# A change to a kernel

A Trainium2 kernel in raw Bass. Each change is traced through the code before it is run; then its result is given, and at the end why.

## The inputs

From the reference program:

~~~python
D_MODEL = 1024
BATCH = 1
SEQ = 256
DEPTH = 1
EPS = 1e-6
NEG_INF = -1e30
FORCE_BONUS = 1e4
NSA_HEADS = 8
NSA_KV_GROUPS = 2
NSA_HPG = NSA_HEADS // NSA_KV_GROUPS
NSA_HEAD_DIM = 64
CMP_BLOCK = 32
CMP_STRIDE = 16
CMP_HIDDEN = 128
SEL_BLOCK = 64
SEL_TOPK = 16
N_LOCAL_FORCED = 2
WINDOW = 512
SEL_Q_CHUNK = 64
Q_BLOCK = 128
MLA_HEADS = 8
MLA_Q_LORA = 256
MLA_KV_LORA = 128
MLA_NOPE_DIM = 64
MLA_ROPE_DIM = 32
MLA_V_DIM = 64
ROPE_THETA = 10000.0
PEER_HEADS = 8
PEER_N_KEYS = 128
PEER_N_EXPERTS = PEER_N_KEYS * PEER_N_KEYS
PEER_QUERY_DIM = 256
PEER_TOPK = 16
PEER_TOKEN_CHUNK = 256
NSA_Q_W = NSA_HEADS * NSA_HEAD_DIM
NSA_KV_W = NSA_KV_GROUPS * NSA_HEAD_DIM
NSA_GATE_W = 3 * NSA_HEADS
MLA_OUT_W = MLA_HEADS * MLA_V_DIM
IN_SPLITS = (NSA_Q_W, NSA_KV_W, NSA_KV_W, NSA_KV_W, NSA_KV_W, NSA_KV_W, NSA_KV_W, NSA_GATE_W,
             MLA_Q_LORA, MLA_KV_LORA, MLA_ROPE_DIM, D_MODEL, D_MODEL)
IN_WIDTH = sum(IN_SPLITS)
~~~

The reference program's inputs, by name, type and shape:

~~~text
x: float32 [1, 256, 1024]
positions: int32 [1, 256]
norm1_g: float32 [1, 1024]
w_in: float32 [1, 1024, 3768]
nsa_cmp_pos_k: float32 [1, 32, 64]
nsa_cmp_w1_k: float32 [1, 2048, 128]
nsa_cmp_w2_k: float32 [1, 128, 64]
nsa_cmp_pos_v: float32 [1, 32, 64]
nsa_cmp_w1_v: float32 [1, 2048, 128]
nsa_cmp_w2_v: float32 [1, 128, 64]
mla_q_norm_g: float32 [1, 256]
mla_kv_norm_g: float32 [1, 128]
mla_w_uq: float32 [1, 256, 768]
mla_w_ukv: float32 [1, 128, 1024]
w_branch_nsa: float32 [1, 512, 1024]
w_branch_mla: float32 [1, 512, 1024]
w_out: float32 [1, 1024, 1024]
norm2_g: float32 [1, 1024]
peer_w_query: float32 [1, 1024, 2048]
peer_sub_keys_1: float32 [1, 128, 128]
peer_sub_keys_2: float32 [1, 128, 128]
peer_expert_down: float32 [1, 16384, 1024]
peer_expert_up: float32 [1, 16384, 1024]
norm_f_g: float32 [1024]
~~~

## The kernel

This version passes the check below. Parts that the changes do not touch are left out, as marked.

~~~python
from contextlib import ExitStack
import numpy as np
import concourse.bass as bass
from concourse import mybir
F32 = mybir.dt.float32
U32 = mybir.dt.uint32
I32 = mybir.dt.int32
ALU = mybir.AluOpType
ACT = mybir.ActivationFunctionType
AXX = mybir.AxisListType.X
P = 128
DM = 1024
TOK = 256
NT = TOK // P
KC = DM // P
HD = 64
NH = 8
NCMP = TOK // 16
ROPE = 32
QKW = HD + ROPE
# ... lines 21 to 24 left out
LOWEST = -3e38
# ... lines 26 to 28 left out
SLOTS = TOP
STEPS = 2 * NH
LAST = STEPS - 1
# ... lines 32 to 41 left out
CHUNKS = [(C_CQ, MLA_W), (C_KCMP, 512), (C_KWIN, 280), (0, 512)] + [(C_GN + 512 * c, 512) for c in range(4)]
CHUNK_UNITS = (2, 7, 10, 14, 16, 18, 20, 22)
class Steps:
    def __init__(self, eng, sem):
        self.eng, self.sem, self.n, self.turn = eng, sem, 0, 0
# ... lines 47 to 55 left out
def bc(ap, dims):
    return bass.AP(ap.tensor, ap.offset, [list(ap.ap[0])] + [list(d) for d in dims])
# ... lines 58 to 66 left out
def block_program(nc, a, out):
    ctx = ExitStack()
    with ctx:
        def sb(name, words, dt=F32):
            return ctx.enter_context(nc.sbuf_tensor(name, [P, words], dt))
        def sem(name):
            return ctx.enter_context(nc.semaphore(name))
        region_q = sb("region_q", 16384)
        region_w = sb("region_w", 16384)
# ... lines 76 to 89 left out
        banks = [ctx.enter_context(nc.psum_tensor(f"bank{i}", [P, 512], F32)) for i in range(4)]
# ... lines 91 to 93 left out
        def view(t, at, *dims):
            n = int(np.prod(dims))
            v = t[:, at:at + n]
            if len(dims) == 2:
                return v.rearrange("p (a b) -> p a b", a=dims[0])
            if len(dims) == 3:
                return v.rearrange("p (a b c) -> p a b c", a=dims[0], b=dims[1])
            return v
        xs = view(x_sb, 0, 2, 1024)
        gt = view(gates, 0, 2, 2048)
        xTv = view(xT, 0, 8, 256)
        gfb = view(xT, 0, 1024)
        oTv = view(oT, 0, 8, 256)
        win = [view(region_q, 4096 * b, 4096) for b in range(2)]
        def chunk(c):
            return win[c % 2][:, 0:8 * CHUNKS[c][1]].rearrange("p (k n) -> p k n", k=KC)
        at = [8192]
        def in_q(*dims):
            v = view(region_q, at[0], *dims)
            at[0] += int(np.prod(dims))
            return v
        biasN = in_q(NH, 384)
# ... lines 116 to 123 left out
        assert at[0] <= 16384
        wq = view(region_q, 0, KC, 2048)
        wbn = view(region_w, 0, 4, 1024)
        wbm = view(region_w, 4096, 4, 1024)
        wo = view(region_w, 8192, KC, 1024)
        at[0] = 4096
        def in_w(*dims):
            v = view(region_w, at[0], *dims)
            at[0] += int(np.prod(dims))
            return v
        w_uqn = in_w(2, NH, HD)
        mlaT = in_w(3, 256)
        rope = in_w(2, 12, 32)
        w_uk = in_w(NH, HD)
        w_uq, w_ukv = view(region_w, 0, 2, NH * QKW), view(region_w, 2 * NH * QKW, NH, 2 * HD)
        w1 = [in_w(16, P) for _ in range(2)]
# ... lines 140 to 153 stand in the diff
        at[0] = 0
        def in_b(*dims):
            v = view(pool_bd, at[0], *dims)
            at[0] += int(np.prod(dims))
            return v
# ... lines 159 to 168 stand in the diff
        biasC = sb("biasC", 256)
        maskC = sb("maskC", 32)
        blkmask = sb("blkmask", 8)
        PTc = sb("PTc", 256)
        coef = sb("coef", 64)
        sums = sb("sums", 56)
        mxs = sb("mxs", 8)
        assert at[0] <= 6400, at[0]
        at[0] = 0
        q_tok = in_b(256)
        q_T = in_b(256)
        top_v = in_b(2, TOP)
        top_if = in_b(2, TOP)
        scrap = in_b(256)
        cand = in_b(256)
        scrap2 = in_b(256)
        hot = in_b(512)
        ts_v = in_b(TOP)
        ab_f = in_b(2, TOP)
        r12 = in_b(2, TOP)
        soft = [in_b(TOP) for _ in range(2)]
        hdn = [in_b(TOP) for _ in range(2)]
        gel = in_b(3, TOP)
        cof = [in_b(TOP) for _ in range(2)]
        diag = in_b(DIAGS, P)
        d_stat = in_b(16)
        assert at[0] <= 5376
        top_i = sb("top_i", 32, U32)
        pos_i = sb("pos_i", 16, U32)
        ab_i = sb("ab_i", 32, U32)
        chosen = [sb(f"chosen{b}", TOP, U32) for b in range(PICKS)]
        pos_i32 = sb("pos_i32", 2, I32)
        x_in = [sem(f"x_in{t}") for t in range(2)]
# ... lines 202 to 213 stand in the diff
        ssq = [sem(f"ssq_x{t}") for t in range(2)]
        xn_ready = sem("xn_ready")
        xt_mm, xt_cp = sem("xt_mm"), sem("xt_cp")
        a_mm, a_cp = sem("a_mm"), sem("a_cp")
        ssq_mla, mla_scaled = sem("ssq_mla"), sem("mla_scaled")
        mt_mm, mt_cp = sem("mt_mm"), sem("mt_cp")
        j_mm = sem("j_mm")
        j_act, j_dve = sem("j_act"), sem("j_dve")
        ang_ready, trig_ready = sem("ang_ready"), sem("trig_ready")
        roped = sem("roped")
        pe_mm, pe_cp = sem("pe_mm"), sem("pe_cp")
        blk_ready = sem("blk_ready")
# ... lines 226 to 229 left out
        s_mm, s_max, p_ready = sem("s_mm"), sem("s_max"), sem("p_ready")
# ... lines 231 to 242 left out
        dn_used, up_used = sem("dn_used"), sem("up_used")
        poly_ready, tanh_ready, cof_ready, diag_ready = (sem(n) for n in ("poly_ready", "tanh_ready", "cof_ready", "diag_ready"))
        xn_in = sem("xn_in")
        hy_ready, ssq3, out_ready, out_sem = sem("hy_ready"), sem("ssq3"), sem("out_ready"), sem("out_sem")
        half_used, hg_ready, out_act = sem("half_used"), sem("hg_ready"), sem("out_act")
        own_dve, own_act, own_pool = sem("own_dve"), sem("own_act"), sem("own_pool")
# ... lines 249 to 256 stand in the diff
            return min(GATE_MM, GATE_PRE + (GATE_MM - GATE_PRE) * (n + 1) // (len(UNITS) + 1))
        def gate_tanh(act, v):
            c, t = v // 2, v % 2
            act.wait_ge(a_mm, 14 + v + 1)
            act.activation(gt[:, t, 512 * c:512 * (c + 1)], banks[6 + v % 2][:, :], ACT.Tanh, scale=0.5).then_inc(a_cp, 1)
        def view_trig_in(v):
# ... lines 263 to 273 left out
        def tile_of(s):
            return s // NH
        def expert_bank(s, half):
            return 2 * tile_of(s) + half
        w_in = a["w_in"]
        tok_rows = [slice(t * P, (t + 1) * P) for t in range(2)]
# ... lines 280 to 288 left out
        cols = [slice(half * 512, (half + 1) * 512) for half in range(2)]
        def up_row(n, at=slice(0, DM)):
            low, slot, _ = up_place(n)
            return ring_dn[slot][:, at] if low else ring_up[:, slot, at]
# ... lines 293 to 295 left out
        block = ctx.enter_context(nc.Block())
        @block.sync
        def _(sp):
            def load_chunk(c):
                c0, n = CHUNKS[c]
                if c == 0:
# ... lines 302 to 309 stand in the diff
                pairs = chunk(c).rearrange("p k (j g c) -> p k j g c", j=4, g=2)
                for g in range(2):
                    for k in range(KC):
                        sp.dma_start(pairs[:, k, :, g, :], w_in[k * P:(k + 1) * P, 256 * g:256 * (g + 1)].rearrange(
                            "p (j c) -> p j c", j=4)).then_inc(win_q_in, 16)
            for t in range(2):
# ... lines 316 to 323 stand in the diff
                sp.dma_start(w2kd[:, c * HD:(c + 1) * HD], a["w2k"]).then_inc(cmp_w_in, 16)
            sp.dma_start(w2v, a["w2v"]).then_inc(cmp_w_in, 16)
            load_chunk(2)
            for v in range(2):
                sp.wait_ge(a_cp, 3 + v)
                for g in range(2):
                    rows = slice(g * HD, (g + 1) * HD)
                    sp.dma_start(kk[v][g][0:HD, :], kvc[v][rows, :]).then_inc(kk_in, 16)
                    sp.dma_start(kk[v][g][HD:P, 0:TOK - 1], kvc[v][rows, 1:TOK]).then_inc(kk_in, 16)
            load_chunk(3)
            for c in range(4, 8):
# ... lines 335 to 346 stand in the diff
            sp.dma_start(wq[:, :, 0:512], query_columns[:, :, 0:512]).then_inc(wq01_in, 16)
            sp.dma_start(wq[:, :, 512:2048], query_columns[:, :, 512:2048]).then_inc(wq_in, 16)
            sp.wait_ge(wo_mm, 4)
            sp.dma_start(gfb, a["norm_f_g"].rearrange("(o n) -> o n", o=1).broadcast_to([P, DM])).then_inc(gf_in, 16)
            sp.wait_ge(out_ready, 1)
            sp.dma_start(out[tok_rows[0], :], xs[:, 0, :]).then_inc(out_sem, 16)
            for half in range(2):
                sp.wait_ge((out_ready, out_act)[half], (2, 1)[half])
                sp.dma_start(out[tok_rows[1], cols[half]], out1(half)).then_inc(out_sem, 16)
            sp.wait_ge(out_sem, 48)
        @block.gpsimd
        def _(pool):
# ... lines 359 to 364 left out
            def rstd(dst, src, n):
                own.link(pool.tensor_scalar(out=dst, in0=src, scalar1=1.0 / n, scalar2=EPS, op0=ALU.mult, op1=ALU.add))
                return pool.tensor_tensor(out=dst, in0=dst, in1=stat[:, 63:64], op=ALU.pow)
# ... lines 368 to 389 left out
            for h in range(NH - 1, -1, -1):
                own.link(pool.tensor_scalar(out=biasN[:, h, :], in0=biasN[:, 0, :], scalar1=-(2.0 ** -(h + 1)), scalar2=None, op0=ALU.mult))
                for t in range(2):
                    span = biasN[:, h, t * P:t * P + (t + 1) * P]
                    pool.affine_select(out=span, in_=span, compare_op=ALU.is_ge, fill=NEG, base=t * P,
                                       pattern=[[-1, (t + 1) * P]], channel_multiplier=1).then_inc(mask_ready, 1)
                if h == 3:
                    for t in range(2):
# ... lines 398 to 403 stand in the diff
                own.link(pool.affine_select(out=span, in_=span, compare_op=ALU.is_ge, fill=0.0, base=t * P - 31,
                                            pattern=[[-16, 16]], channel_multiplier=1))
                own.link(pool.iota(biasC[:, t * P:t * P + 16], [[-16, 16]], base=t * P - 31, channel_multiplier=1,
                                   allow_small_or_imprecise_dtypes=True))
                for h in range(NH - 1, -1, -1):
                    span = biasC[:, t * P + h * 16:t * P + (h + 1) * 16]
# ... lines 410 to 428 left out
            def gather(row, arrived, table, k, s):
                pool.indirect_dma_start(
                    out=row, out_offset=None, in_=table,
                    in_offset=bass.IndirectOffsetOnAxis(ap=chosen[s % PICKS][:, k:k + 1], axis=0)).then_inc(arrived, 16)
# ... lines 433 to 486 left out
        def _(act):
            own = Steps(act, own_act)
            def copy(out_, in_, scale=1.0):
                return act.activation(out_, in_, ACT.Copy, scale=scale)
# ... lines 491 to 496 left out
            for n, name in enumerate(("sub_keys_1", "sub_keys_2")):
                act.dma_start(sk_in[:, n * P:(n + 1) * P], a[name]).then_inc(sk_sem, 16)
            for v, name in enumerate(("pos_k", "pos_v")):
                for half in range(2):
                    act.dma_start(pos_row[half * HD:(half + 1) * HD, v, :],
                                   a[name].rearrange("(l h) d -> h d l", h=2)[half], allow_slow_non_contiguous=True).then_inc(pos_in, 16)
            def a_unit(u, dst, cols=None, scale=1.0):
                act.wait_ge(a_mm, u + 1)
                w = cols or dst.shape[-1]
                return copy(dst, banks[6 + u % 2][:, 0:w], scale)
# ... lines 507 to 509 left out
            for t in range(2):
                act.activation(rope[:, t, 0:8, :], mla_tok[:, t, 0:256].rearrange("p (a b) -> p a b", a=8), ACT.Square,
                               accum_out=stat[:, 4 + 2 * t:5 + 2 * t]).then_inc(ssq_mla, 1)
                act.activation(rope[:, t, 8:12, :], mla_tok[:, t, 256:384].rearrange("p (a b) -> p a b", a=4), ACT.Square,
                               accum_out=stat[:, 5 + 2 * t:6 + 2 * t]).then_inc(ssq_mla, 1)
            a_unit(2, kvc[0]).then_inc(a_cp, 1)
            a_unit(3, kvc[1]).then_inc(a_cp, 1)
            a_unit(4, keyT[0]).then_inc(a_cp, 1)
            for t in range(2):
                a_unit(5 + t, val[0][:, t, :]).then_inc(a_cp, 1)
            a_unit(7, keyT[1]).then_inc(a_cp, 1)
            for t in range(2):
                a_unit(8 + t, val[1][:, t, :], P)
                act.activation(nsag[:, t * 24:(t + 1) * 24], banks[6 + (8 + t) % 2][:, P:P + 24], ACT.Tanh, scale=0.5).then_inc(a_cp, 1)
            act.wait_ge(ang_ready, 1)
            act.activation(trig[:, :, :, :], view_trig_in(ang), ACT.Sin).then_inc(trig_ready, 1)
# ... lines 526 to 544 stand in the diff
            act.wait_ge(kc_mm, 2)
            act.wait_ge(const_ready, 1)
            copy(kcT[0:HD, 0:16], banks[2][0:HD, 0:16])
            copy(kcT[HD:P, 16:32], banks[2][HD:P, 16:32]).then_inc(kc_cp, 1)
            for t in range(2):
                act.wait_ge(sc_max, t + 1)
# ... lines 551 to 553 left out
            for n, (kind, t, j) in enumerate(UNITS):
# ... lines 555 to 557 left out
                K = (t + 1) * P
                for e, h in enumerate(heads(kind, j)):
                    at_sum = (n // 4) * 8 + h
                    act.activation(P_sb[n % 2][:, e, 0:K], S_sb[n % 2][:, e, 0:K], ACT.Exp,
                                   bias=mxs[:, 4 * (n % 2) + 2 + e:4 * (n % 2) + 3 + e],
                                   accum_out=sums[:, at_sum:at_sum + 1]).then_inc(p_ready, 1)
                while KC * (done + 1) <= gate_upto(n - 1):
# ... lines 565 to 569 left out
            for b in range(4):
                act.wait_ge(ot_mm, b + 1)
                t, part = b % 2, b // 2
                copy(oTv[:, 4 * part:4 * part + 4, tok_rows[t]], banks[b][:, :].rearrange("p (a b) -> p a b", a=4)).then_inc(ot_cp, 1)
            def mergedT_copy(t):
                for half in range(2):
                    act.wait_ge(mg_mm, 2 * t + half + 1)
                    copy(xTv[:, 4 * half:4 * half + 4, tok_rows[t]],
# ... lines 578 to 583 left out
            def scaledT_copy(t):
                act.wait_ge(g2_in, 16)
                for half in range(2):
                    act.wait_ge(xt2_mm, 2 * t + half + 1)
                    for k in range(4):
                        last = copy(oTv[:, 4 * half + k, tok_rows[t]], banks[xt2_bank(t, half)][:, k * P:(k + 1) * P],
                                    g2c[:, 4 * half + k:4 * half + k + 1])
                    last.then_inc(xt2_cp, 1)
            def back_copy():
                for half in range(2):
                    act.wait_ge(back_mm, half + 1)
                    own.mark(copy(xn1[:, cols[half]], banks[xt2_bank(1, half)][:, :]))
            def fill_xn1():
                own.wait()
                act.wait_ge(dn_used, NH * SLOTS)
                for half in range(2):
                    copy(xn_ps[:, cols[half]], xn1[:, cols[half]]).then_inc(xn_in, 1)
            def first_query_copy():
                act.wait_ge(q_mm, 1)
                copy(q_T[:, 0:P], first_qT[0]).then_inc(qt_cp, 1)
            def query_copy(p):
                act.wait_ge(q_mm, p + 2)
                copy(q_tok, banks[6][:, 0:256]).then_inc(q_cp, 1)
            def queryT_copy(p):
                act.wait_ge(qt_mm, p)
                copy(q_T, banks[6][:, 256:512]).then_inc(qt_cp, 1)
            def softmax_exp(p):
                act.wait_ge(top_ready, p + 1)
                act.activation(soft[p % 2], ts_v, ACT.Exp, bias=d_stat[:, 0:1], scale=per_token(RSTD, tile_of(p)),
                               accum_out=d_stat[:, 1:2]).then_inc(exp_ready, 1)
            def gelu_tanh(s):
                act.wait_ge(poly_ready, s + 1)
                act.activation(gel[:, 1, :], gel[:, 0, :], ACT.Tanh, scale=per_token(GELU_S1, tile_of(s))).then_inc(tanh_ready, 1)
            def diagonal(k, s):
# ... lines 618 to 621 left out
                act.activation(diag[:, k, :], ident[:, :], ACT.Copy, scale=cof[s % 2][:, k:k + 1]).then_inc(diag_ready, 1)
# ... lines 623 to 633 left out
            for s in range(LAST):
                for k in range(SLOTS):
                    if s == NH - 4 and k == SLOTS - 1:
# ... lines 637 to 643 left out
                if s == NH + 1:
# ... lines 645 to 652 left out
                if s + 1 == NH - 1:
# ... lines 654 to 656 left out
            for nth, k in enumerate(HALVED):
# ... lines 658 to 664 left out
            copy(out1(1), out1(1), stat[:, 27:28]).then_inc(out_act, 1)
        @block.vector
        def _(dve):
            own = Steps(dve, own_dve)
            link = own.link
            for t in range(2):
                dve.wait_ge(x_in[t], 16)
                dve.tensor_tensor_reduce(out=gt[:, t, DM:DM + 512], in0=xs[:, t, 0:512], in1=xs[:, t, 0:512], scale=1.0, scalar=0.0,
# ... lines 673 to 678 left out
            for n in range(4):
                t, half = n // 2, n % 2
                dve.wait_ge(xt_mm, n + 1)
                dve.tensor_tensor(out=xTv[:, 4 * half:4 * half + 4, tok_rows[t]],
                                  in0=banks[xt_bank(t, half)][:, :].rearrange("p (a b) -> p a b", a=4),
                                  in1=bc(g1c[:, 4 * half:4 * half + 1], [[1, 4], [0, P]]), op=ALU.mult).then_inc(xt_cp, 1)
# ... lines 685 to 704 left out
            link(dve.tensor_scalar(out=ang[:, 1, :], in0=ang[:, 1, :], scalar1=magic, scalar2=None, op0=ALU.add))
            link(dve.tensor_scalar(out=ang[:, 1, :], in0=ang[:, 1, :], scalar1=magic, scalar2=None, op0=ALU.subtract))
            for c in (c1, c2, c3):
                link(dve.scalar_tensor_tensor(out=ang[:, 4, :], in0=ang[:, 1, :], scalar=-c, in1=ang[:, 4, :], op0=ALU.mult, op1=ALU.add))
            link(dve.tensor_scalar(out=ang[:, 3, :], in0=ang[:, 4, :], scalar1=float(np.pi / 2), scalar2=None, op0=ALU.add))
            link(dve.tensor_scalar(out=ang[:, 2, :], in0=ang[:, 3, :], scalar1=float(np.pi), scalar2=two_pi, op0=ALU.is_gt, op1=ALU.mult))
# ... lines 711 to 719 stand in the diff
                dve.tensor_tensor(out=mlaT[:, :, tok_rows[t]], in0=banks[2 + t][:, 0:384].rearrange("p (a b) -> p a b", a=3),
                                  in1=bc(gmc[:, 0:1], [[1, 3], [0, P]]), op=ALU.mult).then_inc(mt_cp, 1)
            dve.wait_ge(kk_in, 8 * 16)
            dve.wait_ge(mask_ready, 17)
            for v in range(2):
                for g in range(2):
                    dve.tensor_tensor(out=blk[v][:, :, 16 * g:16 * g + 15],
                                      in0=bc(kk[v][g][:, 0:1], [[2, 16], [16, 15]]),
                                      in1=bc(pos_row[:, v, 0:1], [[1, 16], [0, 15]]), op=ALU.add).then_inc(blk_ready, 1)
            dve.wait_ge(trig_ready, 1)
            dve.wait_ge(j_mm, 3)
            dve.wait_ge(ssq_mla, 4)
            for t in range(2):
                src = bc(mla_tok[:, t, 384:385], [[0, 4], [1, ROPE]])
# ... lines 734 to 736 left out
                dve.tensor_copy(rope[:, t, 8:12, :], src).then_inc(own_dve, 1)
# ... lines 738 to 740 left out
                cos = bc(trig[:, 0, t, 0:1], [[0, 12], [1, 16]])
                sin = bc(trig[:, 1, t, 0:1], [[0, 12], [1, 16]])
# ... lines 743 to 752 left out
                dve.engine_nop().then_inc(roped, 1)
            for t, b in enumerate((3, 0)):
# ... lines 755 to 764 left out
            dve.tensor_copy(hvrep.rearrange("p (g j n) -> p g j n", g=2, j=4),
                            bc(cmpw[:, 4, 32:33], [[16, 2], [0, 4], [1, 16]])).then_inc(hid_ready, 1)
            dve.wait_ge(kc_cp, 1)
            dve.tensor_tensor(out=VBD.rearrange("p (h d) -> p h d", h=NH), in0=bc(banks[2][:, 64:65], [[0, NH], [1, HD]]),
                              in1=bc(blkmask[:, 0:1], [[1, NH], [0, HD]]), op=ALU.mult).then_inc(vbd_ready, 1)
            dve.wait_ge(a_cp, 10)
            link(dve.tensor_scalar(out=nsag[:, :], in0=nsag[:, :], scalar1=0.5, scalar2=0.5, op0=ALU.mult, op1=ALU.add))
            def heads_scaled(dst, src, scal):
                return dve.tensor_tensor(out=dst.rearrange("p (h d) -> p h d", h=NH), in0=src.rearrange("p (h d) -> p h d", h=NH),
                                         in1=bc(scal, [[1, NH], [0, HD]]), op=ALU.mult)
            for t in range(2):
                sc = Sc[:, t * P:(t + 1) * P]
                sc3 = sc.rearrange("p (h n) -> p h n", h=NH)
# ... lines 778 to 780 left out
                dve.tensor_tensor(out=sc3, in0=sc3, in1=bc(coef[:, 32:33], [[1, NH], [0, 16]]), op=ALU.subtract).then_inc(sc_max, 1)
                dve.wait_ge(sc_max, t + 1)
            for t in range(2):
                sc3 = Sc[:, t * P:(t + 1) * P].rearrange("p (h n) -> p h n", h=NH)
                dve.wait_ge(sc_exp, t + 1)
                link(dve.tensor_tensor(out=sc3, in0=sc3, in1=bc(maskC[:, 16 * t:16 * t + 1], [[0, NH], [1, 16]]), op=ALU.mult))
# ... lines 787 to 799 left out
            def combine(gi):
                kind, t, _ = UNITS[4 * gi]
# ... lines 802 to 804 left out
                if kind == "mla":
                    heads_scaled(o_tmp if t == 0 else o_mla1[:, :], banks[4 + gi % 2][:, :], coef[:, 48:49]).then_inc(o_done, 1)
                    return
                which = 1 if kind == "sel" else 2
# ... lines 809 to 812 left out
            N = len(UNITS)
            for n in range(N + 3):
                if 2 <= n < N + 2:
                    m = n - 2
                    w = 2 * (UNITS[m][1] + 1) * P
# ... lines 818 to 821 left out
                if n < N:
                    kind, t, j = UNITS[n]
                    K = (t + 1) * P
                    dve.wait_ge(s_mm, n + 1)
                    if n >= 2:
                        dve.wait_ge(p_ready, 2 * (n - 1))
                    for e, h in enumerate(heads(kind, j)):
                        bias = maskM[:, t * P:t * P + K] if kind == "mla" else biasN[:, h, t * P:t * P + K]
                        m = 4 * (n % 2) + e
                        dve.tensor_tensor_reduce(out=S_sb[n % 2][:, e, 0:K], in0=banks[e][:, 0:K], in1=bias,
                                                 scale=1.0, scalar=LOWEST, op0=ALU.add, op1=ALU.max, accum_out=mxs[:, m:m + 1]).then_inc(own_dve, 1)
# ... lines 833 to 852 left out
            def scaledT_copy(half):
                dve.wait_ge(xt2_mm, half + 1)
                dve.tensor_tensor(out=oTv[:, 4 * half:4 * half + 4, tok_rows[0]],
                                  in0=banks[xt2_bank(0, half)][:, :].rearrange("p (a b) -> p a b", a=4),
                                  in1=bc(g2c[:, 4 * half:4 * half + 1], [[1, 4], [0, P]]), op=ALU.mult).then_inc(xt2_cp, 1)
# ... lines 858 to 866 left out
            def top16(*searches):
                for values, index, src, scratch in searches:
                    own.mark(dve.max(values[:, 0:8], src))
                yield
                own.wait()
                for values, index, src, scratch in searches:
                    own.mark(dve.match_replace(scratch, values[:, 0:8], src, LOWEST))
                for values, index, src, scratch in searches:
                    own.mark(dve.max_index(index[:, 0:8], values[:, 0:8], src))
                yield
                own.wait()
                for values, index, src, scratch in searches:
# ... lines 879 to 881 left out
                for values, index, src, scratch in searches:
# ... lines 883 to 889 left out
            def decode(p, ranks, shift):
# ... lines 891 to 901 left out
                own.mark(dve.tensor_tensor(out=hot4, in0=bc(ab_f[:, 0, ranks.start:ranks.start + 1], [[TOP, 2], [1, 8], [0, n]]),
                                           in1=bc(io16[:, 0:1], [[0, 2], [0, 8], [1, n]]), op=ALU.is_equal))
                yield
                own.wait()
                own.mark(dve.tensor_tensor(out=hot4, in0=hot4, in1=bc(top_if[:, 0, 0:1], [[TOP, 2], [0, 8], [1, n]]), op=ALU.mult))
# ... lines 907 to 914 left out
            def choose_by_eight(p):
                best, rest = slice(0, 8), slice(8, 16)
# ... lines 917 to 926 left out
                own.mark(dve.tensor_tensor(out=few.rearrange("p (a b) -> p a b", a=8), in0=bc(top_v[:, 0, 0:1], [[1, 8], [0, 8]]),
                                           in1=bc(top_v[:, 1, 0:1], [[0, 8], [1, 8]]), op=ALU.add))
# ... lines 929 to 952 left out
                own.mark(dve.tensor_tensor(out=cand.rearrange("p (a b) -> p a b", a=TOP), in0=bc(top_v[:, 0, 0:1], [[1, TOP], [0, TOP]]),
                                           in1=bc(top_v[:, 1, 0:1], [[0, TOP], [1, TOP]]), op=ALU.add))
# ... lines 955 to 969 left out
            def choose(p):
# ... lines 971 to 976 left out
                own.mark(dve.tensor_tensor(out=cand.rearrange("p (a b) -> p a b", a=TOP), in0=bc(top_v[:, 0, 0:1], [[1, TOP], [0, TOP]]),
                                           in1=bc(top_v[:, 1, 0:1], [[0, TOP], [1, TOP]]), op=ALU.add))
# ... lines 979 to 993 left out
                own.mark(dve.tensor_tensor(out=hot4, in0=bc(ab_f[:, 0, 0:1], [[TOP, 2], [1, TOP], [0, TOP]]),
                                           in1=bc(io16[:, 0:1], [[0, 2], [0, TOP], [1, TOP]]), op=ALU.is_equal))
# ... lines 996 to 998 left out
                own.mark(dve.tensor_tensor(out=hot4, in0=hot4, in1=bc(top_if[:, 0, 0:1], [[TOP, 2], [0, TOP], [1, TOP]]), op=ALU.mult))
# ... lines 1000 to 1016 left out
            def dot(k, s):
                dve.wait_ge(dn_in[k % RING], (2 * s + k // RING + 1) * 16)
                row = ring_dn[k % RING]
                dve.tensor_tensor_reduce(out=row, in0=xn_ps[:, :], in1=row, scale=1.0, scalar=0.0,
# ... lines 1021 to 1035 left out
            def add_row(k, at=slice(0, DM)):
                arrived, count = up_landed(LAST * SLOTS + k)
                dve.wait_ge(arrived, count)
                return dve.scalar_tensor_tensor(out=xs[:, 1, at], in0=up_row(LAST * SLOTS + k, at), scalar=cof[1][:, k:k + 1],
                                                in1=xs[:, 1, at], op0=ALU.mult, op1=ALU.add)
            def norm_f(t, at=slice(0, DM)):
                dve.scalar_tensor_tensor(out=xs[:, t, at], in0=xs[:, t, at], scalar=stat[:, 26 + t:27 + t], in1=gfb[:, at],
# ... lines 1043 to 1050 left out
            for s in range(STEPS):
                if tile_of(s) != tile_of(s - 1) or s == 0:
                    dve.wait_ge(xn_in, 2 * tile_of(s) + 2)
                for k in range(SLOTS):
# ... lines 1055 to 1081 left out
                    if s == NH + 1 and k == 8:
                        dve.wait_ge(up_used, NH * SLOTS)
# ... lines 1084 to 1087 left out
                    if s == NH + 4 and k == 8:
# ... lines 1089 to 1111 left out
        def _(pe):
            idn = ident[:, :]
            def mm(out_, lhsT, rhs, start=True, stop=True):
                return pe.matmul(out_, lhsT, rhs, start=start, stop=stop)
# ... lines 1116 to 1118 left out
            def running(n):
                for _ in range(n):
                    mm(banks[0][:, 0:P], idn, idn)
# ... lines 1122 to 1137 left out
            def transposed(w, rows):
                b = a_bank()
                for k in range(KC):
                    last = mm(b[:, 0:TOK], rows(w[:, k, :]), xTv[:, k, :], k == 0, k == KC - 1)
                return last.then_inc(a_mm, 1)
            def by_token(w, t, c0, n):
                b = a_bank()
                for k in range(KC):
# ... lines 1146 to 1152 stand in the diff
                    m = gate_done[0]
                    v, k = m // KC, m % KC
                    c, t = v // 2, v % 2
                    if k == 0:
                        if t == 0:
                            arrived(4 + c)
                        a_bank()
                    last = mm(banks[6 + v % 2][:, :], xTv[:, k, tok_rows[t]], chunk(4 + c)[:, k, :], k == 0, k == KC - 1)
                    if k == KC - 1:
                        last.then_inc(a_mm, 1)
                    gate_done[0] += 1
            for t in range(2):
                b = a_bank()
                for k in range(KC):
                    pe.wait_ge(xt_cp, 2 * t + k // 4 + 1)
                    if t == 0:
# ... lines 1169 to 1176 stand in the diff
            for t in range(2):
                pe.wait_ge(mla_scaled, 2 * t + 2)
                for b in range(3):
                    last = tr(banks[2 + t][:, b * P:(b + 1) * P], mla_tok[:, t, b * P:(b + 1) * P])
                last.then_inc(mt_mm, 1)
            arrived(2)
            transposed(chunk(2), lambda w: w[:, 0:P])
            for t in range(2):
                by_token(chunk(2), t, P, P + 24)
            pe.wait_ge(sk_sem, 32)
            pe.wait_ge(mt_cp, 2)
# ... lines 1188 to 1194 stand in the diff
                    for k in range(2):
                        last = mm(banks[b][:, e * 256:(e + 1) * 256], w_uqn[:, k, 2 * pr:2 * pr + 2, :].rearrange("p h c -> p (h c)"), mlaT[:, k, :], k == 0, k == 1)
                last.then_inc(j_mm, 1)
            for t in range(2):
                for k in range(2):
                    last = mm(banks[4][:, t * 256:(t + 1) * 256], mlaT[:, k, tok_rows[t]], w_uq[:, k, :].rearrange("p (h c) -> p h c", h=NH)[:, :, HD:QKW], k == 0, k == 1)
            last.then_inc(j_mm, 1)
            for n, b in enumerate((5, 2)):
                for e in range(2):
                    pr = 2 * n + e
                    last = mm(banks[b][:, e * 256:(e + 1) * 256], w_uk[:, 2 * pr:2 * pr + 2, :].rearrange("p h c -> p (h c)"), mlaT[:, 2, :])
                last.then_inc(j_mm, 1)
            for t, b in enumerate((3, 0)):
                if t == 1:
                    pe.wait_ge(j_act, 1)
                else:
                    pe.wait_ge(sk_cp, 1)
                mm(banks[b][:, :], mlaT[:, 2, tok_rows[t]], w_ukv[:, :, HD:2 * HD]).then_inc(j_mm, 1)
            pe.wait_ge(win_q_in, 16 * 2 * KC)
            for j in range(4):
                transposed(chunk(3), lambda w, j=j: w[:, j * P:(j + 1) * P])
            for t, b in enumerate((1, 4)):
                pe.wait_ge(roped, 2 if t else 1)
                if t == 0:
                    pe.wait_ge(j_act, 2)
# ... lines 1220 to 1222 left out
            pe.wait_ge(blk_ready, 4)
            pe.wait_ge(cmp_w_in, 80)
            pe.wait_ge(j_act, 3)
            for v in range(2):
                for l in range(16):
                    last = mm(banks[5][:, 32 * v:32 * v + 32], w1[v][:, l, :], blk[v][:, l, :], l == 0, l == 15)
# ... lines 1229 to 1233 left out
            pe.wait_ge(j_act, 4)
            mm(banks[2][:, 0:32], w2kd, cmpw[:, 4, 0:32]).then_inc(kc_mm, 1)
            mm(banks[2][:, 64:128], hvrep, w2v).then_inc(kc_mm, 1)
# ... lines 1237 to 1239 left out
            for t in range(2):
                if t == 1:
                    pe.wait_ge(pe_cp, 1)
                by_group = banks[t][:, 0:P].rearrange("p (g j n) -> p g j n", g=2, j=4)
                for j in range(4):
                    last = mm(by_group[:, :, j, :], qT[:, j, tok_rows[t]], kcT[:, :].rearrange("p (g n) -> p g n", g=2))
# ... lines 1246 to 1253 left out
            pe.wait_ge(pe_cp, 2)
            for t in range(2):
                pe.wait_ge(ptc_cp, t + 1)
                mm(banks[4 + t][:, :], PTc[:, t * P:(t + 1) * P], VBD).then_inc(oc_mm, 1)
            def scores(n):
                kind, t, j = UNITS[n]
                K = (t + 1) * P
                if n == 0:
# ... lines 1262 to 1278 stand in the diff
                pe.wait_ge(p_ready, 2 * n + 2)
                if n >= 2:
                    pe.wait_ge(pt_cp, n - 1)
                elif n == 1:
                    pe.wait_ge(ptc_cp, 2)
                for e in range(2):
                    for c in range(t + 1):
                        at_ = (e * (t + 1) + c) * P
                        last = tr(banks[2 + n % 2][:, at_:at_ + P], P_sb[n % 2][:, e, c * P:(c + 1) * P])
                last.then_inc(pt_mm, 1)
            def values(n):
                kind, t, j = UNITS[n]
# ... lines 1291 to 1297 left out
                for e, h in enumerate(heads(kind, j)):
                    for c in range(t + 1):
                        at_ = (e * (t + 1) + c) * P
                        if kind == "mla":
                            v = vml[:, c, h * HD:(h + 1) * HD]
                        else:
                            v = val[0 if kind == "sel" else 1][:, c, e * HD:(e + 1) * HD]
                        last = mm(banks[4 + gi % 2][:, h * HD:(h + 1) * HD], PT_sb[n % 2][:, at_:at_ + P], v, c == 0, c == t)
                last.then_inc(pv_mm, 1)
            def outputT(b):
                src = (o_nsa[0], o_nsa[1], o_tmp, o_mla1)[b]
                pe.wait_ge(o_done, b + 3)
                for k in range(4):
                    last = tr(banks[b][:, k * P:(k + 1) * P], src[:, k * P:(k + 1) * P])
                last.then_inc(ot_mm, 1)
            N = len(UNITS)
# ... lines 1314 to 1334 left out
            def branch_part(t, n, ks):
                part, half = n // 2, n % 2
                for k in ks:
                    last = mm(banks[y_bank(t, n)][:, :], oTv[:, 4 * part + k, tok_rows[t]],
# ... lines 1339 to 1349 left out
            def w_out_part(t, half, ks):
                pe.wait_ge(mg_cp, 2 * t + max(ks) // 4 + 1)
                for k in ks:
                    last = mm(banks[wo_bank(t, half)][:, :], xTv[:, k, tok_rows[t]], wo[:, k, half * 512:(half + 1) * 512], k == 0, k == KC - 1)
                if KC - 1 in ks:
# ... lines 1355 to 1362 left out
            def back(t, signal):
                pe.wait_ge(xt2_cp, 2 * t + 2)
                for half in range(2):
                    for k in range(4):
                        last = tr(banks[xt2_bank(t, half)][:, k * P:(k + 1) * P], oTv[:, 4 * half + k, tok_rows[t]])
                    last.then_inc(signal, 1)
            def first_query(d, half):
                pe.wait_ge(xt2_cp, half + 1)
                for k in range(4 * half, 4 * half + 4):
                    last = mm(first_qT[d], wq[:, k, d * P:(d + 1) * P], oTv[:, k, tok_rows[0]], k == 0, k == KC - 1)
                if half == 1:
                    last.then_inc(q_mm, 1)
            def query(p):
                t, head = tile_of(p), p % NH
# ... lines 1377 to 1380 left out
                for k in range(KC):
                    last = mm(banks[6][:, 0:256], oTv[:, k, tok_rows[t]], wq[:, k, head * 256:(head + 1) * 256], k == 0, k == KC - 1)
# ... lines 1383 to 1389 left out
            def key_scores(p):
# ... lines 1391 to 1393 left out
                for half in range(2):
                    last = mm(banks[7][:, half * P:(half + 1) * P], q_T[:, half * P:(half + 1) * P], skT[:, half * P:(half + 1) * P])
                last.then_inc(key_mm, 1)
            def weigh(k, s, start=False, stop=(), nth=None):
                pe.wait_ge(diag_ready, s * SLOTS + (k if nth is None else nth) + 1)
                n = s * SLOTS + k
                arrived, count = up_landed(n)
                pe.wait_ge(arrived, count)
                for half in range(2):
                    last = mm(banks[expert_bank(s, half)][:, :], diag[:, k, :], up_row(n, cols[half]), start, half in stop)
                last.then_inc(up_used, 1)
            def weigh_half(k, nth, stop):
                pe.wait_ge(diag_ready, LAST * SLOTS + nth + 1)
                n = LAST * SLOTS + k
                arrived, count = up_landed(n)
                pe.wait_ge(arrived, count)
                return mm(banks[expert_bank(LAST, 0)][:, :], diag[:, k, :], up_row(n, cols[0]), False, stop)
# ... lines 1411 to 1419 left out
            branch_part(0, 3, range(2))
            mergedT(0, 0)
            branch_part(0, 3, range(2, 4))
            pe.wait_ge(wo_in, 16)
            for half in range(2):
# ... lines 1425 to 1430 stand in the diff
            w_out_part(0, 1, range(6, 8))
            pe.wait_ge(wq01_in, 16)
            first_query(0, 0)
            hiddenT(0, 1)
            first_query(1, 0)
            first_query(0, 1)
# ... lines 1437 to 1457 left out
            def weigh_turn(t, k, s):
                pe.wait_ge(diag_ready, s * SLOTS + k + 1)
                pe.wait_ge(up_in[k % RING], (2 * s + k // RING + 1) * 16)
                for half in range(2):
                    last = mm(banks[2 * t + half][:, :], diag[:, k, :], ring_up[:, k % RING, cols[half]], False, False)
                last.then_inc(up_used, 1)
            def query_turn(t, head, p):
                pe.wait_ge(xt2_cp, 2 * t + 2)
                pe.wait_ge(q_cp, p - 1)
                for k in range(KC):
                    last = mm(banks[6][:, 0:256], oTv[:, k, tok_rows[t]], wq[:, k, bass.ds(head * 256, 256)], k == 0, k == KC - 1)
                last.then_inc(q_mm, 1)
            def step_turn(t, s, ask=None, ahead=0):
                for n in range(SLOTS):
# ... lines 1472 to 1474 left out
                    if ask is not None:
                        if k == 5:
                            query_turn(ask, s + 4 - NH * ask, s + 4)
# ... lines 1478 to 1500 left out
            with pe.Fori(4, NH) as i:
                step_turn(0, i, ask=1, ahead=-1)
            weigh(SLOTS - 1, NH - 1, stop=(0, 1))
            weigh(0, NH, start=True)
            with pe.Fori(NH, NH + 4) as i:
                step_turn(1, i, ask=1, ahead=1)
            with pe.Fori(NH + 4, LAST - 1) as i:
# ... lines 1508 to 1510 left out
            for nth, k in enumerate(WEIGHED):
                weigh(k, LAST, stop=(1,) if k == WEIGHED[-1] else (), nth=nth)
            for nth, k in enumerate(HALVED):
                last = weigh_half(k, len(WEIGHED) + nth, stop=k == HALVED[-1])
            last.then_inc(half_used, 1)
_NAMES = {"w_in": "w_in", "norm1_g": "norm1_g", "pos_k": "nsa_cmp_pos_k", "w1k": "nsa_cmp_w1_k", "w2k": "nsa_cmp_w2_k",
          "pos_v": "nsa_cmp_pos_v", "w1v": "nsa_cmp_w1_v", "w2v": "nsa_cmp_w2_v", "mla_q_norm_g": "mla_q_norm_g",
          "mla_kv_norm_g": "mla_kv_norm_g", "w_uq": "mla_w_uq", "w_ukv": "mla_w_ukv", "wb_nsa": "w_branch_nsa",
          "wb_mla": "w_branch_mla", "w_out": "w_out", "norm2_g": "norm2_g", "w_query": "peer_w_query",
          "sub_keys_1": "peer_sub_keys_1", "sub_keys_2": "peer_sub_keys_2", "expert_down": "peer_expert_down",
          "expert_up": "peer_expert_up", "norm_f_g": "norm_f_g", "x": "x", "positions": "positions"}
def kernel(**inputs):
# ... lines 1523 to 1526 left out
    for short, name in _NAMES.items():
# ... lines 1528 to 1531 left out
        args[short] = nc.dram_tensor(f"in_{short}", v.shape, mybir.dt.from_np(v.dtype), kind="ExternalInput").ap()
    out = nc.dram_tensor("out", (TOK, DM), F32, kind="ExternalOutput").ap()
# ... lines 1534 to 1536 left out
~~~

## The check

Each version is built for the chip and then run in the instruction-level simulator with its race detector on. The run must end, and the outputs must be finite and agree with the reference within bounds. A version can fail by a data race, a semaphore race, a deadlock, NaN or inf, wrong values, a read of memory that it has not written, or a refusal by the build. The simulator fills memory that was never written with NaN and refuses most reads of bytes that still belong to an earlier tile.

## Change 1, to the kernel above

~~~diff
--- before.py
+++ after.py
@@ -140,14 +140,17 @@
         kvc = [in_w(256) for _ in range(2)]
         kk = [[in_w(256) for _ in range(2)] for _ in range(2)]
         blk = [in_w(16, 32) for _ in range(2)]
+        assert at[0] <= 14336
+        km = view(region_w, 14336, 8, 256).rearrange("p (j e) n -> p j e n", e=2)
+        at[0] = 2 * NH * QKW + NH * 2 * HD
         mla_tok = in_w(2, MLA_W)
         ropt = [in_w(12, 16) for _ in range(2)]
         trig = in_w(2, 2, 16)
         ang = in_w(5, 32)
         pos_row = in_w(2, 16)
+        assert at[0] <= 4096
         w2kd, w2v, hvrep = sb("w2kd", P)[:, :], sb("w2v", HD)[:, :], sb("hvrep", P)[:, :]
         cmpw = view(sb("cmpw", 320), 0, 5, 64)
-        assert at[0] <= 16384
         ring_dn = [gates[:, 0:1024], gates[:, 1024:2048], dn_spare[:, :], view(pool_bd, 5376, 1024)]
         ring_dn += [view(region_w, 1024 * r, 1024) for r in range(4)]
         ring_up = view(region_w, 4096, RING, 1024)
@@ -159,10 +162,8 @@
         qT = in_b(4, 256)
         keyT = [in_b(256) for _ in range(2)]
         val = [in_b(2, P) for _ in range(2)]
-        qnT = in_b(4, 256)
-        knT = in_b(4, 256)
+        qm = in_b(8, 256).rearrange("p (j e) n -> p j e n", e=2)
         vml = in_b(2, 512)
-        peT = in_b(3, 256)
         VBD = in_b(512)
         nsag = sb("nsag", 48)
         kcT = sb("kcT", 32)
@@ -202,12 +203,14 @@
         win_in = [sem(f"win_in{b}") for b in range(2)]
         win_q_in = sem("win_q_in")
         win0_in = [sem(f"win0_in{k}") for k in range(KC)]
+        win1_in = [sem(f"win1_in{h}") for h in range(2)]
         g1_in = sem("g1_in")
         vec_in, mla_w_in, mla_w_packed, cmp_w_in, g2_in, sk_sem, pos_in = (sem(n) for n in (
             "vec_in", "mla_w_in", "mla_w_packed", "cmp_w_in", "g2_in", "sk_sem", "pos_in"))
         wbn_in, wbm_in, wo_in, wq_in, gf_in = (sem(n) for n in ("wbn_in", "wbm_in", "wo_in", "wq_in", "gf_in"))
         wq01_in = sem("wq01_in")
-        kk_in = sem("kk_in")
+        kk_in, wo_late_in = sem("kk_in"), sem("wo_late_in")
+        clear = sem("clear")
         id_ready, mask_ready, const_ready = sem("id_ready"), sem("mask_ready"), sem("const_ready")
         sk_mm, sk_cp = sem("sk_mm"), sem("sk_cp")
         rstd1, rstd_mla, rstd2, rstd3 = (sem(n) for n in ("rstd1", "rstd_mla", "rstd2", "rstd3"))
@@ -249,8 +252,7 @@
         UNITS = [(kind, t, j) for kind in ("sel", "win", "mla") for t in range(2) for j in range(4)]
         def heads(kind, j):
             return (2 * j, 2 * j + 1) if kind == "mla" else (j, 4 + j)
-        def rope_quad(h):
-            return 2 * (h % 2) + h // 2 % 2
+        HALVES = (slice(0, HD), slice(HD, P))
         GATE_MM = 4 * NT * KC
         GATE_HID, GATE_CMP, GATE_PRE = 11, 18, 20
         def gate_upto(n):
@@ -302,8 +304,12 @@
                     for k in range(KC):
                         sp.dma_start(chunk(0)[:, k, :], w_in[k * P:(k + 1) * P, c0:c0 + n]).then_inc(win0_in[k], 16)
                     return
-                if c >= 2:
-                    sp.wait_ge(a_mm, CHUNK_UNITS[c - 2])
+                if c == 1:
+                    for half in range(2):
+                        sp.dma_start(chunk(1)[:, :, 256 * half:256 * (half + 1)],
+                                     w_in[:, c0 + 256 * half:c0 + 256 * (half + 1)].rearrange("(k p) n -> p k n", p=P)).then_inc(win1_in[half], 16)
+                    return
+                sp.wait_ge(a_mm, CHUNK_UNITS[c - 2])
                 if c != 3:
                     sp.dma_start(chunk(c), w_in[:, c0:c0 + n].rearrange("(k p) n -> p k n", p=P)).then_inc(win_in[c % 2], 16)
                     return
@@ -316,8 +322,10 @@
                 sp.dma_start(xs[:, t, :], a["x"][tok_rows[t], :]).then_inc(x_in[t], 16)
             load_chunk(0)
             load_chunk(1)
+            sp.wait_ge(win0_in[KC - 1], 16)
             sp.dma_start(w_uq, a["w_uq"].rearrange("(k p) n -> p k n", p=P)).then_inc(mla_w_in, 16)
             sp.dma_start(w_ukv, a["w_ukv"].rearrange("p (h c) -> p h c", h=NH)).then_inc(mla_w_in, 16)
+            sp.wait_ge(win1_in[1], 16)
             for v, name in enumerate(("w1k", "w1v")):
                 sp.dma_start(w1[v], a[name].rearrange("(l p) n -> p l n", p=P)).then_inc(cmp_w_in, 16)
             for c in range(2):
@@ -335,12 +343,18 @@
                 load_chunk(c)
                 if c == 5:
                     sp.wait_ge(j_mm, 7)
+                    sp.wait_ge(blk_ready, 4)
+                    sp.wait_ge(roped, 2)
+                    sp.wait_ge(ssq_mla, 4)
                     sp.dma_start(wbn, a["wb_nsa"].rearrange("(k p) n -> p k n", p=P)).then_inc(wbn_in, 16)
             sp.wait_ge(pe_cp, 2)
             sp.wait_ge(vbd_ready, 1)
             sp.wait_ge(kc_cp, 1)
             sp.dma_start(wbm, a["wb_mla"].rearrange("(k p) n -> p k n", p=P)).then_inc(wbm_in, 16)
-            sp.dma_start(wo, a["w_out"].rearrange("(k p) n -> p k n", p=P)).then_inc(wo_in, 16)
+            out_rows = a["w_out"].rearrange("(k p) n -> p k n", p=P)
+            sp.dma_start(wo[:, 0:6, :], out_rows[:, 0:6, :]).then_inc(wo_in, 16)
+            sp.wait_ge(s_mm, len(UNITS))
+            sp.dma_start(wo[:, 6:8, :], out_rows[:, 6:8, :]).then_inc(wo_late_in, 16)
             sp.wait_ge(ot_cp, 4)
             sp.wait_ge(a_mm, CHUNK_UNITS[-1])
             query_columns = a["w_query"].rearrange("(k p) n -> p k n", p=P)
@@ -398,6 +412,8 @@
                         for part, width in enumerate((256, 128)):
                             pool.wait_ge(ssq_mla, 2 * t + part + 1)
                             rstd(stat[:, 8 + 2 * t + part:9 + 2 * t + part], stat[:, 4 + 2 * t + part:5 + 2 * t + part], width).then_inc(rstd_mla, 1)
+            pool.memset(qm, 0.0)
+            pool.memset(km, 0.0).then_inc(clear, 1)
             own.link(pool.memset(maskC[:, :], 1.0))
             for t in range(2):
                 span = maskC[:, t * 16:(t + 1) * 16]
@@ -526,19 +542,28 @@
             act.wait_ge(sk_mm, 1)
             copy(skT[:, :], banks[3][:, 0:256]).then_inc(sk_cp, 1)
             mla_scale = float(np.float32(QKW ** -0.5))
+            def by_rows(dst, b, n, scale=1.0):
+                pairs = banks[b][:, :].rearrange("p (a b) -> p a b", a=2)
+                for e, rows in enumerate(HALVES):
+                    last = copy(dst[rows, 2 * n:2 * n + 2, e, :], pairs[rows], scale)
+                last.then_inc(j_act, 1)
+            act.wait_ge(clear, 1)
             for b in range(2):
                 act.wait_ge(j_mm, b + 1)
-                copy(qnT[:, 2 * b:2 * b + 2, :], banks[b][:, :].rearrange("p (a b) -> p a b", a=2), mla_scale).then_inc(j_act, 1)
+                by_rows(qm, b, b, mla_scale)
             for n, b in enumerate((5, 2)):
                 act.wait_ge(j_mm, 4 + n)
-                copy(knT[:, 2 * n:2 * n + 2, :], banks[b][:, :].rearrange("p (a b) -> p a b", a=2)).then_inc(j_act, 1)
+                by_rows(km, b, n)
             for j in range(4):
                 a_unit(10 + j, qT[:, j, :], scale=HD ** -0.5).then_inc(a_cp, 1)
             for t, b in enumerate((1, 4)):
                 act.wait_ge(pe_mm, t + 1)
                 src = banks[b][:, 0:384].rearrange("p (a b) -> p a b", a=3)
-                copy(peT[:, 0:2, tok_rows[t]], src[:, 0:2, :], mla_scale)
-                copy(peT[:, 2, tok_rows[t]], src[:, 2, :]).then_inc(pe_cp, 1)
+                for quad in range(4):
+                    rows, e = slice(32 * quad, 32 * (quad + 1)), 1 - quad // 2
+                    copy(qm[rows, quad % 2::2, e, tok_rows[t]], src[rows, 0:2, :], mla_scale)
+                    last = copy(km[rows, quad % 2::2, e, tok_rows[t]], bc(src[rows, 2, 0:1], [[0, 2], [1, P]]))
+                last.then_inc(pe_cp, 1)
             act.wait_ge(hid_u, 1)
             act.activation(cmpw[:, 2, :], cmpw[:, 1, :], ACT.Tanh, scale=GELU_S).then_inc(hid_t, 1)
             gate_tanh(act, 0)
@@ -711,9 +736,12 @@
             link(dve.tensor_tensor(out=ang[:, 3, :], in0=ang[:, 3, :], in1=ang[:, 2, :], op=ALU.subtract))
             dve.tensor_scalar(out=ang[:, 3:5, :], in0=ang[:, 3:5, :], scalar1=3.1415925, scalar2=-3.1415925, op0=ALU.min, op1=ALU.max).then_inc(ang_ready, 1)
             dve.wait_ge(mla_w_in, 32)
-            for k in range(2):
-                dve.tensor_copy(w_uqn[:, k, :, :], w_uq[:, k, :].rearrange("p (h c) -> p h c", h=NH)[:, :, 0:HD]).then_inc(mla_w_packed, 1)
-            dve.tensor_copy(w_uk, w_ukv[:, :, 0:HD]).then_inc(mla_w_packed, 1)
+            for e in range(2):
+                for k in range(2):
+                    dve.tensor_copy(w_uqn[:, k, :, :].rearrange("p (j e) c -> p j e c", e=2)[:, :, 1 - e, :],
+                                    w_uq[:, k, :].rearrange("p (j e c) -> p j e c", e=2, c=QKW)[:, :, e, 0:HD]).then_inc(mla_w_packed, 1)
+                dve.tensor_copy(w_uk.rearrange("p (j e) c -> p j e c", e=2)[:, :, 1 - e, :],
+                                w_ukv.rearrange("p (j e) c -> p j e c", e=2)[:, :, e, 0:HD]).then_inc(mla_w_packed, 1)
             dve.wait_ge(vec_in, 32)
             for t in range(2):
                 dve.wait_ge(mt_mm, t + 1)
@@ -1146,7 +1174,7 @@
                     last = mm(b[:, 0:n], xTv[:, k, tok_rows[t]], w[:, k, c0:c0 + n], k == 0, k == KC - 1)
                 return last.then_inc(a_mm, 1)
             def arrived(c):
-                pe.wait_ge(win_in[c % 2], 16 * (c // 2 + (1 if c in (1, 3) else 0)))
+                pe.wait_ge(win_in[c % 2], 16 * (c // 2 - c % 2))
             gate_done = [0]
             def gate_step(upto):
                 while gate_done[0] < upto:
@@ -1169,8 +1197,9 @@
                         pe.wait_ge(win0_in[k], 16)
                     last = mm(b[:, 0:MLA_W], xTv[:, k, tok_rows[t]], chunk(0)[:, k, :], k == 0, k == KC - 1)
                 last.then_inc(a_mm, 1)
-            arrived(1)
             for b in range(3):
+                if b % 2 == 0:
+                    pe.wait_ge(win1_in[b // 2], 16)
                 transposed(chunk(1), lambda w, b=b: w[:, b * P:(b + 1) * P])
             for t in range(2):
                 by_token(chunk(1), t, 384, P)
@@ -1188,7 +1217,7 @@
             for n in range(2):
                 last = tr(banks[3][:, n * P:(n + 1) * P], sk_in[:, n * P:(n + 1) * P])
             last.then_inc(sk_mm, 1)
-            pe.wait_ge(mla_w_packed, 3)
+            pe.wait_ge(mla_w_packed, 6)
             for b in range(2):
                 for e in range(2):
                     pr = 2 * b + e
@@ -1262,17 +1291,12 @@
                     pe.wait_ge(sc_max, 2)
                 else:
                     pe.wait_ge(s_max, n)
-                rope_part = kind == "mla"
-                for e in range(2):
-                    rows = slice(e * HD, (e + 1) * HD)
-                    q_part, k_part = (qnT, knT[:, j, :]) if rope_part else (qT, keyT[0 if kind == "sel" else 1])
-                    last = mm(banks[e][:, 0:K], q_part[rows, j, tok_rows[t]], k_part[rows, 0:K], True, not rope_part)
-                if rope_part:
-                    for e, h in enumerate(heads(kind, j)):
-                        at_ = 32 * rope_quad(h)
-                        quad = slice(at_, at_ + 32)
-                        last = pe.matmul(banks[e][:, 0:K], peT[quad, h // 4, tok_rows[t]], peT[quad, 2, 0:K], start=False, stop=True,
-                                         tile_position=(at_, 0))
+                for e, rows in enumerate(HALVES):
+                    if kind == "mla":
+                        q_part, k_part = qm[:, j, 1 - e, tok_rows[t]], km[:, j, 1 - e, 0:K]
+                    else:
+                        q_part, k_part = qT[rows, j, tok_rows[t]], keyT[0 if kind == "sel" else 1][rows, 0:K]
+                    last = mm(banks[e][:, 0:K], q_part, k_part)
                 last.then_inc(s_mm, 1)
             def turn(n):
                 t = UNITS[n][1]
@@ -1425,6 +1449,7 @@
                 w_out_part(0, half, range(4))
                 if half == 0:
                     mergedT(0, 1)
+            pe.wait_ge(wo_late_in, 16)
             w_out_part(0, 0, range(4, 8))
             w_out_part(0, 1, range(4, 6))
             hiddenT(0, 0)
~~~

### Trace

1. The diff, in order.
 - region_w: `km` at 14336. `mla_tok`, `ropt`, `trig`, `ang`, `pos_row` move to words from 2560.
 - pool_bd: `qm` replaces `qnT`/`knT`; `peT` goes.
 - New semaphores `win1_in[2]`, `wo_late_in`, `clear`.
 - `rope_quad` goes, `HALVES` comes.
 - SP: chunk 1 in two halves, two pacing waits, three waits before `wbn`, and `wo` split 6+2.
 - Pool: two memsets.
 - ACT: `by_rows`, and per-quadrant rope copies.
 - DVE: packing swapped within pairs, 6 increments.
 - PE: `arrived`, `win1_in`, `mla_w_packed` 6, one MLA score matmul per head, a `wo_late_in` wait.

2. Space in region_w. From 4096: w_uqn 1024→5120, mlaT 768→5888, rope 768→6656, w_uk 512→7168, w1 4096→11264, kvc 512→11776, kk 1024→12800, blk 1024→13824. That is under 14336. `km` is 2048 words and ends at 16384. The low part starts at 1536+1024=2560: mla_tok 832→3392, ropt 384→3776, trig 64→3840, ang 160→4000, pos_row 32→4032. `assert at[0] <= 4096` holds, and `w_uq`/`w_ukv` end at 2560.

3. Space in pool_bd. qT 1024, keyT 512→1536, val 512→2048, qm 2048→4096, vml 1024→5120, VBD 512→5632. The limit is 6400. VBD now lies where peT was. Its readers are the `oc_mm` matmuls, which PE issues before any `scores`, so it is dead earlier than peT was. `qm` occupies exactly the old qnT/knT words.

4. Does the `wbn` load (words 0..4095) overwrite live data? Readers of w_uq/w_ukv: the DVE packing reaches PE through `mla_w_packed`. PE's matmuls are covered by `j_mm` 7 (2+1+2+2=7). mla_tok is read by the ACT squares (`ssq_mla` 4), by the PE transposes (before `j_mm`), and by the DVE rope copy (before `roped` 2). ang is read by the Sin, whose `trig_ready` DVE awaits before rope. trig and ropt are used before `roped`. pos_row is read by the blk adds, covered by `sp.wait_ge(blk_ready, 4)`. Every printed reader has a wait. The inner rope lines are left out, but `roped` already vouches for their results to PE.

5. Can those waits cycle? `blk_ready` needs `kk_in`, issued before chunk 3, and `mask_ready` 17. `roped` needs `j_mm` 3, `trig_ready` and `ssq_mla`. None needs `wbn` or chunks 6 and 7. The pacing waits on `win0_in[KC-1]` and `win1_in[1]` follow their own DMAs in SP's stream. No cycle arises.

6. Chunk arrival. PE waits `win1_in[0]` at b=0, whose half holds columns 0..255, so b=1 (128..255) is inside it. At b=2 it waits `win1_in[1]`, which covers 256..511 and the two `by_token` calls at 384. `arrived`: c=2 gives 16*(1-0)=16; c=4 32; c=6 48. On the odd semaphore chunk 1 no longer increments and chunk 3 uses `win_q_in`, so c=5 needs 16*(2-1)=16 and c=7 32. All match. Could two in-flight loads mix their engine increments? Chunk 4 is issued after `a_mm` 10, reached only once PE has consumed chunk 2. Chunk 7 follows `a_mm` 20, past chunk 5's gate units 14..17. The counts stay unambiguous.

7. Packing. For e=0,1 head 2j+e goes to slot 1-e, with three increments each, 6 in all, matching `pe.wait_ge(mla_w_packed, 6)`. The matmul for pair pr then gives the odd head in rows 0..63 and the even head in rows 64..127. `by_rows` puts rows 0..63 into slot 0 and rows 64..127 into slot 1. So slot 1 holds head 2j in its upper rows. Shapes are [64,2,256] on both sides. The pair indexes are 0,1 and 2,3 for n=0 and n=1.

8. Rope rows. The removed formula places head h in block h//4, quad 2*(h%2)+h//2%2, so quad q of block a holds head 4a+2*(q%2)+q//2. The new copy writes `quad % 2::2`, hence j=2a+q%2, slot 1-q//2, which is the slot for parity q//2. Quads 0 and 1 fill rows 0..63 of slot 1, and quads 2 and 3 fill rows 64..127 of slot 0. These are exactly the rows that nope leaves free. Each j uses one 32-row quad, and the other 32 rows stay zero from the memsets. `km` receives the key block in the same quad and the same j: `bc(src[rows, 2, 0:1], [[0, 2], [1, P]])` keeps the partition entry and reads columns 256..383 twice, [32,2,128]. `scores` with e=0 takes slot 1, head 2j; e=1 takes slot 0, head 2j+1. `heads` returns (2j, 2j+1). The scale is applied to both q parts and to neither k part. K=128 or 256 fits one bank.

9. Operand legality. ACT reads PSUM fp32 and writes SBUF, starting at partitions 0, 32, 64 or 96. Pool's memsets are in SBUF only. The matmul contracts over 128 partitions with equal starts, so no tile position is needed.

10. Clear order. The first memset, `pool.memset(qm, 0.0)`, has no increment. The Trainium skill states that each Q7 core starts the next instruction after its share of the last one, and an instruction completes when all eight cores are done. So `km`'s completion implies `qm`'s. ACT's `act.wait_ge(clear, 1)` precedes `by_rows` and all rope copies. Does Pool reach it? Its waits on another engine in the mask loop are on `ssq_mla`, which ACT increments earlier. PE reads qm/km after `pe.wait_ge(pe_cp, 2)`, downstream of every ACT write.

11. Banks and `j_act`. `by_rows` increments once, on its second copy, so 1..4 keep their meaning. ACT is a strict FIFO, so the first half was also read before bank 0, 1, 5 or 2 is reused.

12. `wo` split. Rows 0..5 cover 8192..14335: w1, kvc, kk and blk, as earlier. Rows 6 and 7 are exactly `km`. `sp.wait_ge(s_mm, len(UNITS))` waits for 24 score groups, one increment each, so the last read of `km` is complete. Its writers precede PE through `pe_cp`. PE's `range(4)` parts read rows 0..3. `pe.wait_ge(wo_late_in, 16)` stands before `range(4, 8)`. The scores need nothing SP issues after that wait: the gate chunks, wbn and wbm come earlier.

13. Names. `rope_quad` is gone. Every printed use is gone with it, while left-out lines around the rope stage cannot be seen. `HALVES` differs from `HALVED`.

14. Weighing. No printed line yields a fault. The riskiest access is the late `wo[:, 6:8, :]` write over `km`, closed by `sp.wait_ge(s_mm, len(UNITS))` in front and `wo_late_in` behind. Next is `wbn` over the moved scratch, closed by the three new waits. The forecast is that the version should pass.

Verdict before the run: it passes the check (chance of passing: 88 in 100).

### Result

The version passed the check. It also gave the right result on a Trainium2 chip.

## Why change 1 passed

A near version failed with a semaphore race:

~~~text
SemaphoreRace: PE (I-6039) waits for semaphore $125 wo_in >= 16, which can be met by SP (I-119) (incremented it to 16) and also by SP (I-121) (incremented it to 32): on hardware the wait may pass after either.
~~~

From that version to this one:

~~~diff
--- before.py
+++ after.py
@@ -210,5 +210,5 @@
         wbn_in, wbm_in, wo_in, wq_in, gf_in = (sem(n) for n in ("wbn_in", "wbm_in", "wo_in", "wq_in", "gf_in"))
         wq01_in = sem("wq01_in")
-        kk_in = sem("kk_in")
+        kk_in, wo_late_in = sem("kk_in"), sem("wo_late_in")
         clear = sem("clear")
         id_ready, mask_ready, const_ready = sem("id_ready"), sem("mask_ready"), sem("const_ready")
@@ -355,5 +355,5 @@
             sp.dma_start(wo[:, 0:6, :], out_rows[:, 0:6, :]).then_inc(wo_in, 16)
             sp.wait_ge(s_mm, len(UNITS))
-            sp.dma_start(wo[:, 6:8, :], out_rows[:, 6:8, :]).then_inc(wo_in, 16)
+            sp.dma_start(wo[:, 6:8, :], out_rows[:, 6:8, :]).then_inc(wo_late_in, 16)
             sp.wait_ge(ot_cp, 4)
             sp.wait_ge(a_mm, CHUNK_UNITS[-1])
@@ -1450,5 +1450,5 @@
                 if half == 0:
                     mergedT(0, 1)
-            pe.wait_ge(wo_in, 32)
+            pe.wait_ge(wo_late_in, 16)
             w_out_part(0, 0, range(4, 8))
             w_out_part(0, 1, range(4, 6))
~~~

The easiest place to break was the split `w_out` load. Its first part adds 16 to `wo_in`. The second part is held back by `sp.wait_ge(s_mm, len(UNITS))`, because rows 6 and 7 of `wo` are the words of `km`. It adds 16 to `wo_late_in`. PE waits for `wo_in` at 16 before `range(4)` and for `wo_late_in` at 16 before `range(4, 8)`, so each wait has one DMA that can meet it.

In the near version both DMAs used `wo_in`, and PE later waited for 32. Nothing makes SP hold the second DMA until PE has passed its first wait or until the first DMA has completed. The message names that wait, `wo_in >= 16`, and two SP increments that can meet it, I-119 and I-121. SP's printed program adds to `wo_in` only with the two `wo` DMAs, so these are the two.

The message says that the wait may pass after either, and the Trainium skill's DMA page gives the reason: a DMA's 16 arrives as separate engine completions, so two in-flight DMAs on one semaphore can make up 16 before the first has landed. PE could then read rows 0 to 3 too early. The final wait for 32 would not protect those reads. That stale read on a chip was not run.

The values hold because each rope quadrant goes into the rows its head's nope part leaves zero, after `act.wait_ge(clear, 1)`.

The trace in hindsight. The forecast was right. Step 12 decided it, with the `wo_late_in` wait and the `s_mm` guard over `km`. It treated memory order there, and whether the scores need anything SP issues after its wait. The question of mixed increments, asked in step 6 for the chunks, was not asked for `wo_in`, though the separate name answers it.

Step 6 is false in "Chunk 7 follows `a_mm` 20": `CHUNK_UNITS[c - 2]` is `CHUNK_UNITS[5]`, which is 18. "chunk 5's gate units 14..17" is false too: counted from zero those are chunks 4 and 5, and chunk 5's are 16 and 17. `a_mm` 18 still means chunk 5 is consumed, so the conclusion stands.

Steps 4 and 13 leaned partly on left-out rope lines. The pass settles them for the simulator, and the chip run gave the right result.

To carry over. When one load is split into two DMAs with separate consumer waits, check that the second DMA's increment to the semaphore of the first wait is ordered after that wait or after the first DMA's increment. Otherwise give it a semaphore of its own, or let the first wait take the total of both.
